# A change to a kernel

A Trainium2 kernel in raw Bass. Each change is traced through the code before it is run; then its result is given, and at the end why.

## The inputs

From the reference program:

~~~python
D_MODEL = 2048
BATCH = 1
SEQ = 256
DEPTH = 1
DEC_BATCH = 8
DEC_SEQ = 4
PAST_LEN = 2048
PAGE_SIZE = 128
MIX_WIDTH = D_MODEL
GLA_WIDTH = MIX_WIDTH // 2
GLA_HEADS = 4
GLA_DV = GLA_WIDTH // GLA_HEADS
GLA_DK = GLA_DV // 2
GLA_GATE_RANK = 16
GLA_TAU = 16.0
GLA_CHUNK = 16
MOBA_WIDTH = MIX_WIDTH - GLA_WIDTH
MOBA_HEADS = 8
MOBA_DH = MOBA_WIDTH // MOBA_HEADS
MOBA_BLOCK = 256
MOBA_TOPK = 3
MOBA_QBLOCK = 16
PEER_HEADS = 8
PEER_NKEYS = 128
PEER_EXPERTS = PEER_NKEYS * PEER_NKEYS
PEER_TOPK = 16
PEER_QDIM = 128
PEER_TOKEN_BLOCK = 128
PLE_DIM = 256
RMS_EPS = 1e-6
IN_WIDTHS = (GLA_HEADS * GLA_DK, GLA_HEADS * GLA_DK, GLA_WIDTH, GLA_WIDTH, GLA_GATE_RANK,
             MOBA_WIDTH, MOBA_WIDTH, MOBA_WIDTH)
IN_TOTAL = sum(IN_WIDTHS)
kernel_name = 'hymba_gla_moba_peer_decode_step'
_drawn_inputs = setup_inputs
def setup_inputs(seed: int = 0) -> dict:
    key = jax.random.key(seed)
    ks = jax.random.split(key, 24)
    n_pages = PAST_LEN // PAGE_SIZE
    n_used = DEC_BATCH * n_pages
    n_phys = n_used + (n_used + 3) // 4
    D = D_MODEL
    gla_k = GLA_HEADS * GLA_DK
    def nrm(k, shape, s=1.0):
        return s * jax.random.normal(k, shape, jnp.float32)
    return {
        'x_prompt': nrm(ks[0], (BATCH, SEQ, D)),
        'x_sample': nrm(ks[1], (DEC_BATCH, DEC_SEQ, D)),
        'cache_k': nrm(ks[2], (DEPTH, n_phys, PAGE_SIZE, MOBA_HEADS, MOBA_DH)),
        'cache_v': nrm(ks[3], (DEPTH, n_phys, PAGE_SIZE, MOBA_HEADS, MOBA_DH)),
        'state_gla': nrm(ks[4], (DEPTH, DEC_BATCH, GLA_HEADS, GLA_DK, GLA_DV)),
        'page_table': jax.random.permutation(ks[5], n_phys)[:n_used].reshape(DEC_BATCH, n_pages).astype(jnp.int32),
        'p_prompt': nrm(ks[6], (DEPTH, BATCH, SEQ, PLE_DIM)),
        'p_sample': nrm(ks[7], (DEPTH, DEC_BATCH, DEC_SEQ, PLE_DIM)),
        'g_mix': 1.0 + nrm(ks[8], (DEPTH, D), 0.1),
        'w_in': nrm(ks[9], (DEPTH, D, IN_TOTAL), D ** -0.5),
        'w_gate_up': nrm(ks[10], (DEPTH, GLA_GATE_RANK, gla_k), GLA_GATE_RANK ** -0.5),
        'b_gate': nrm(ks[11], (DEPTH, gla_k), 0.1),
        'g_gla_out': 1.0 + nrm(ks[12], (DEPTH, GLA_DV), 0.1),
        'w_out': nrm(ks[13], (DEPTH, MIX_WIDTH, D), MIX_WIDTH ** -0.5),
        'g_ffn': 1.0 + nrm(ks[14], (DEPTH, D), 0.1),
        'w_peer_q': nrm(ks[15], (DEPTH, D, PEER_HEADS * PEER_QDIM), D ** -0.5),
        'peer_sub_keys': nrm(ks[16], (DEPTH, PEER_HEADS, 2, PEER_NKEYS, PEER_QDIM // 2), (PEER_QDIM // 2) ** -0.5),
        'peer_u': nrm(ks[17], (DEPTH, PEER_EXPERTS, D), D ** -0.5),
        'peer_v': nrm(ks[18], (DEPTH, PEER_EXPERTS, D), PEER_HEADS ** -0.5),
        'w_ple_gate': nrm(ks[19], (DEPTH, D, D), D ** -0.5),
        'w_ple_proj': nrm(ks[20], (DEPTH, PLE_DIM, D), PLE_DIM ** -0.5),
        'g_final': 1.0 + nrm(ks[21], (D,), 0.1),
    }
def setup_inputs(seed=0):
    import zlib
    import numpy as np
    out = dict(_drawn_inputs(seed))
    spreads = {}
    factors = {}
    for name, (base, spread) in spreads.items():
        noise = np.random.default_rng([zlib.crc32(name.encode()), seed]).standard_normal(out[name].shape)
        drawn = base * np.exp(spread * noise) if base else spread * noise
        out[name] = __import__('jax').numpy.asarray(drawn.astype(out[name].dtype))
    for name, factor in factors.items():
        out[name] = (out[name] * factor).astype(out[name].dtype)
    return out
~~~

## The kernel

This version passes the check below. Parts that the changes do not touch are left out, as marked.

~~~python
from contextlib import ExitStack
import numpy as np
import concourse.bass as bass
from concourse import mybir
F32 = mybir.dt.float32
I32 = mybir.dt.int32
U32 = mybir.dt.uint32
ALU = mybir.AluOpType
ACT = mybir.ActivationFunctionType
AX = mybir.AxisListType
P = 128
D = 2048
KT = D // P
T = 256
DB, TQ = 8, 4
TS = DB * TQ
N = T + TS
PAST, PAGE = 2048, 128
NPG = PAST // PAGE
NBLK = PAST // 256
GH, GDK, GDV = 4, 128, 256
MH, DH = 8, 128
RANK = 16
# ... lines 24 to 30 left out
SCALE = float(DH) ** -0.5
QG, KG, RG, VG, QM, KM, VM = 0, 4, 8, 16, 24, 32, 40
OT = VG
NIN = 48
NMO = 24
GT3 = (NIN - NMO) // DB
NOUT, NPQ, NPLE = 16, 8, 16
SLOTS = 4
WT = KT * P
WS = WT + KT * RANK
# ... lines 41 to 51 left out
ZW = 32
class Link:
    def __init__(self, eng, sem):
        self.eng, self.sem, self.n, self.turn, self.per = eng, sem, 0, None, 0
    def count(self):
        return self.n if self.turn is None else self.turn * self.per + self.n
    def __call__(self, ins):
        self.n += 1
        ins.then_inc(self.sem, 1)
        self.eng.wait_ge(self.sem, self.count())
# ... lines 62 to 67 left out
def program(nc, A, O):
    ctx = ExitStack()
    with ctx:
        def sb(name, shape, dt=F32):
            return ctx.enter_context(nc.sbuf_tensor(name, shape, dt))
        def sem(name):
            return ctx.enter_context(nc.semaphore(name))
        xT = sb("xT", [P, KT, N])
        aT = sb("aT", [P, KT, N])
        wring = sb("wring", [P, SLOTS, WS])
        big = sb("big", [P, 28160])
        ident = sb("ident", [P, P])
# ... lines 80 to 82 left out
        states = sb("states", [P, 3, GH * GDV])
# ... lines 84 to 90 left out
        small = sb("small", [P, 64])
        ebend = sb("ebend", [P, GH, DB])
        qe = sb("qe", [P, GH, TS])
        tokb = sb("tokb", [TS, DB])
# ... lines 95 to 101 stand in the diff
        flata = aT[:, :, :].rearrange("p k n -> p (k n)")
        chunk = [r[:, i * GH * N:(i + 1) * GH * N].rearrange("p (h n) -> p h n", n=N)
                 for r in (flatx, flata) for i in range(4)]
        cumb, dist_e, eq, ek, qs, ks = chunk[0:6]
        osq = flatx[:, 0:8 * N].rearrange("p (j n) -> p j n", n=N)
        st = states[:, :, :].rearrange("p s c -> p (s c)")
        gatt, gatt_s, gatt_top = st[:, 0:1024], st[0:TS, 1024:1152], st[:, 1152:1664]
        gtmp, gtmp_s = st[:, 1664:2688], st[0:TS, 2688:2816]
        gsp = st[:, 1024:2048]
        pdist = flata[:, 2304:2688]
# ... lines 112 to 118 stand in the diff
        kendT = kflat[:, 5632:5632 + GH * N].rearrange("p (h n) -> p h n", n=N)
        pprobT = [kflat[:, 6784 + i * 384:7168 + i * 384] for i in range(2)]
        late = flatx[:, GH * N:]
        sbias, sprobT, so = (late[:, a:b] for a, b in ((0, 512), (1024, 1536), (1536, 2560)))
        sown = late[0:TS, 2560:2560 + DB * TS].rearrange("p (b k) -> p b k", k=TS)
        sownp, sownT = late[0:TS, 2816:2848], late[0:TS, 2848:2880]
        rows = late[:, 2880:3072]
        rowpair = [rows[:, i * TS:(i + 1) * TS] for i in range(2)]
# ... lines 127 to 132 stand in the diff
        psums = st[:, 848:848 + DB * (NPG // 4)]
        cnat = big[:, 0:3 * D].rearrange("p (t c) -> p t c", c=D)
        slot = [big[:, 2 * D + PH * N + k * D:2 * D + PH * N + (k + 1) * D] for k in range(8)]
        o = 10 * D + PH * N
        prod = big[:, o:o + D]
        o += D
        weight = big[:, o:o + 3 * P]
        o += 3 * P
        hid = big[:, o:o + 3 * P]
# ... lines 142 to 211 left out
        ps = ctx.enter_context(nc.psum_tensor("ps", [P, 8, 512], F32))
        epsc = small[:, 20:21]
        def sems(text):
            return [sem(n) for n in text.split()]
        subk_in = sem("subk_in")
        const_in, x_again, late_in, ple_in = sems("const_in x_again late_in ple_in")
        x_in = [sem(f"x_in{q}") for q in range(4)]
        sums_done, attn_in, gproj_free, gbank_free = sems("sums_done attn_in gproj_free gbank_free")
        gproj_in = [sem(f"gproj_in{j}") for j in range(GT3)]
        w_in = [sem(f"w_in{k}") for k in range(SLOTS)]
        w_slots_free = sem("w_slots_free")
        banks_free = sem("banks_free")
        ones_set, eps_set, gmix_in, raw_set = sems("ones_set eps_set gmix_in raw_set")
        squares, sum_sq, roots, normed, y_ready = sems("squares sum_sq roots normed y_ready")
        sq_added, emb_mm, emb_out = sems("sq_added emb_mm emb_out")
        z_done, z_out, gate_mm, gate_out, loga_ln = sems("z_done z_out gate_mm gate_out loga_ln")
        vt_done, vt_out = sems("vt_done vt_out")
        exps_in, exps_out = sems("exps_in exps_out")
        lev_in, lev_mm, lev_out = sems("lev_in lev_mm lev_out")
        kend_in, kexp_out, kend_t, kend_out = sems("kend_in kexp_out kend_t kend_out")
        og_mm, og_out, gs_mm, gs_out = sems("og_mm og_out gs_mm gs_out")
        state_in = [sem(f"state_in{i}") for i in range(2)]
        state_out, states_gone, vb_done, state_mm, state_new = sems("state_out states_gone vb_done state_mm state_new")
# ... lines 235 to 246 stand in the diff
        u_in = [sem(f"u_in{k}") for k in range(UR)]
        vt_in = [sem(f"vt_in{k}") for k in range(VR)]
        top_done, exp_done, late_idx, u_read, gelu_done, coef_done = sems("top_done exp_done late_idx u_read gelu_done coef_done")
        diag_set, pe_units, yn_out, yt_mm, yt_out = sems("diag_set pe_units yn_out yt_mm yt_out")
        sig_done, gate_done, el_done, sqr_done, ssq_mm, tile_mm = sems("sig_done gate_done el_done sqr_done ssq_mm tile_mm")
        pass_in = [sem(f"pass_in{k}") for k in range(3)]
        wple_in = ([(pass_in[p % 3], 16 * (p // 3 + 1)) for p in range(8)] +
                   [(w_in[k], (NMO + NOUT) // SLOTS * 16 + (64 if k < 2 else 0) + 16) for k in range(SLOTS)] +
                   [(x_in[k], 32) for k in range(4)])
        again_in = [sem(f"again_in{k}") for k in range(2)] + gproj_in
        again_at = [16, 16] + [DB * 16 + 16] * GT3
        sq_summed = sem("sq_summed")
        sample_step = sem("sample_step")
        dve_own, act_own, stored, kv_stored, waits_over = sems("dve_own act_own stored kv_stored waits_over")
        HS_OUT, HST_MM, HST_OUT, GATES_MM, GATES_OUT, HS_NEW, HS_SQ, SS_MM, SS_OUT, YS_READY = range(1, 11)
        block = ctx.enter_context(nc.Block())
# ... lines 263 to 268 stand in the diff
        turns = NU // UNITS
        heads = 2 * PH
        tops = [0, 1]
# ... lines 272 to 279 left out
        def _(sp):
# ... lines 281 to 285 left out
            sp.dma_start(gmix[:, :], A["g_mix"]).then_inc(gmix_in, 16)
            for k in range(SLOTS):
                sp.dma_start(wring[:, k, 0:WT], A["w_in"][k + NIN - NMO, :, :]).then_inc(w_in[k], 16)
            for dst, src in consts:
                sp.dma_start(dst, src).then_inc(const_in, 16)
            def weights(turn, width, src, first):
                for k in range(SLOTS):
                    sp.wait_ge(w_slots_free, (turn + first) * SLOTS + k + 1)
                    sp.dma_start(wring[:, k, 0:width], src[bass.ds(turn * SLOTS + k, 1), :, :]
                                 .rearrange("a p w -> p (a w)")).then_inc(w_in[k], 16)
# ... lines 296 to 312 stand in the diff
                             .rearrange("a p w -> p (a w)")).then_inc(gproj_in[j], 16)
            def moba_weights(i, k):
# ... lines 315 to 330 stand in the diff
                    for c in range(2):
# ... lines 332 to 348 stand in the diff
            for t, (lo, n) in enumerate(TT):
# ... lines 350 to 365 stand in the diff
            sp.dma_start(pdist, A["pdist"]).then_inc(late_in, 16)
            sp.wait_ge(pT_mm, DB)
            sp.dma_start(subk[:, :, :], A["subk"]).then_inc(subk_in, 16)
            weights(0, WT, A["w_out"], W_OUT)
            sp.wait_ge(kv_stored, 16 * 4)
            sp.wait_ge(og_done, 8)
            sp.dma_start(xT[:, :, :], A["xT"]).then_inc(x_again, 16)
            with sp.Fori(1, NOUT // SLOTS) as i:
                weights(i, WT, A["w_out"], W_OUT)
            for h in range(NPQ):
                if h < 2:
                    sp.wait_ge(w_slots_free, NMO + NOUT + h + 1)
                else:
                    sp.wait_ge(query_mm, h - 1)
                sp.dma_start(wring[:, h % 2, 0:WT], A["w_pq"][h, :, :]).then_inc(w_in[h % 2], 16)
# ... lines 381 to 383 left out
            sp.dma_start(pleT, A["pleT"]).then_inc(ple_in, 16)
            sp.wait_ge(top_done, tops.index(heads + PH - 1) + 1)
            for k in range(2):
                sp.dma_start(pnat[k], A["w_pp"][:, k, :]).then_inc(ple_in, 16)
            sp.dma_start(gfins, A["g_fins"]).then_inc(ple_in, 16)
            sp.dma_start(alike2, A["alike"]).then_inc(ple_in, 16)
            for p in range(NPLE):
# ... lines 391 to 400 left out
                sp.dma_start(homes[p], A["w_ple"][GATE_ORDER[p], :, :]).then_inc(wple_in[p][0], 16)
            for p in range(TRANSIENT):
                sp.wait_ge(pe_units, NU - VR + p + 1)
                sp.dma_start(again[p], A["w_ple"][GATE_ORDER[p], :, :]).then_inc(again_in[p], 16)
# ... lines 405 to 411 left out
        def _(pool):
            pool.memset(ones[:, :], 1.0).then_inc(ones_set, 1)
            def state_load(b, par):
                pool.dma_start(gstate[par], A["s0"][bass.ds(b, 1), :, :].rearrange("a p c -> p (a c)")).then_inc(state_in[par], 16)
            def state_store(b, par):
                pool.wait_ge(state_new, b + 1)
                then_plain(pool)
                pool.dma_start(O["s_new"][bass.ds(b, 1), :, :].rearrange("a p c -> p (a c)"), gstate[par]).then_inc(state_out, 16)
                pool.wait_ge(state_out, (b + 1) * 16)
                then_plain(pool)
            pool.wait_ge(sot_mm, DB)
# ... lines 423 to 441 left out
            def gather_v(j):
# ... lines 443 to 446 left out
                pool.indirect_dma_start(vring2[j % VR], None, A["vt"],
                                        bass.IndirectOffsetOnAxis(ap=eidx[:, j:j + 1], axis=0)).then_inc(vt_in[j % VR], 16)
# ... lines 449 to 466 left out
        def _(act):
            own = Link(act, act_own)
            for q in range(4):
                act.dma_start(xT[:, 4 * q:4 * q + 4, :], A["xT"][:, 4 * q:4 * q + 4, :]).then_inc(x_in[q], 16)
            def root(n):
                act.wait_ge(sum_sq, n)
                act.activation(rstd[:, :], ps[:, 7, 0:N], ACT.Sqrt, bias=epsc, scale=1.0 / D).then_inc(roots, 1)
            def copy_out(i, first, dst):
                for k in range(SLOTS):
                    act.wait_ge(w_slots_free, (i + first) * SLOTS + k + 1 + SLOTS)
                    act.activation(dst[:, bass.ds(i * SLOTS + k, 1), :].rearrange("p a n -> p (a n)"), ps[:, k, 0:N],
                                   ACT.Copy).then_inc(banks_free, 1)
            def value_out(m):
                t, q = (m % 6) // 2, m % 2
                lo, n = TT[t]
                act.wait_ge(vt_done, m + 1)
                act.activation(vnat[0:n, t, (2 * (m < 6) + q) * 512:(2 * (m < 6) + q + 1) * 512], ps[0:n, vbank[m], :], ACT.Copy).then_inc(vt_out, 1)
# ... lines 484 to 490 left out
            act.activation(zT, ps[:, 6, 0:N], ACT.Copy).then_inc(z_out, 1)
# ... lines 492 to 498 left out
            own(act.activation(ek, ek, ACT.Exp, scale=-1.0))
            act.activation(ek, ek, ACT.Ln, bias=1.0).then_inc(loga_ln, 1)
            act.wait_ge(banks_free, 2 * SLOTS)
            with act.Fori(1, NMO // SLOTS) as i:
                copy_out(i, 0, proj[:, NIN - NMO:NIN, :])
            for m in range(6):
# ... lines 505 to 511 stand in the diff
                act.activation(sownp, sownp, ACT.Exp, bias=small[0:TS, 16:17], accum_out=small[0:TS, 19:20]).then_inc(sx_done, 1)
            def probabilities_out(b):
# ... lines 514 to 536 stand in the diff
            act.activation(kendT, kendT, ACT.Exp).then_inc(kexp_out, 1)
            act.activation(qe[:, :, :], cumb[:, :, T:N], ACT.Exp).then_inc(kexp_out, 1)
            act.activation(ebend[:, :, :], cumb[:, :, T + TQ - 1:N:TQ], ACT.Exp).then_inc(kexp_out, 1)
            def decays(m):
                n = N if m < 2 else T
                act.wait_ge(exps_in, m + 1)
                act.activation(eq[:, :, 0:n], dist_e[:, :, 0:n], ACT.Relu, scale=-1.0)
                own(act.activation(ek[:, :, 0:n], dist_e[:, :, 0:n], ACT.Relu))
                act.activation(eq[:, :, 0:n], eq[:, :, 0:n], ACT.Exp, scale=-1.0)
                act.activation(ek[:, :, 0:n], ek[:, :, 0:n], ACT.Exp, scale=-1.0).then_inc(exps_out, 1)
            def prompt_exps(h):
# ... lines 548 to 550 left out
                act.activation(pbias[s], pdist, ACT.Copy, scale=2.0 ** (-8.0 * (h + 1) / MH)).then_inc(pb_done, 1)
                act.wait_ge(pq_s, h + 1)
                for q, (lo, n) in enumerate(((0, P), (P, 2 * P))):
                    act.activation(pprob[s][:, lo:lo + n], pprob[s][:, lo:lo + n], ACT.Exp, bias=small[:, 4 * s + q:4 * s + q + 1],
                                   accum_out=small[:, 8 + 4 * s + q:9 + 4 * s + q]).then_inc(pe_done, 1)
            def prompt_copies(h):
                act.wait_ge(pt_mm, h + 1)
                act.activation(pprobT[h % 2], ps[:, 7, 0:384], ACT.Copy).then_inc(pt_out, 1)
                act.wait_ge(po_mm, h + 1)
                act.activation(proj[:, OT + 8 + h, 0:T], ps[:, 7, 0:T], ACT.Copy).then_inc(po_out, 1)
            act.wait_ge(late_in, 16)
            for m in range(len(LEVELS) + 1):
                decays(m)
                if m == 0:
                    for t, (lo, n) in enumerate(TT):
                        act.wait_ge(kend_t, t + 1)
                        act.activation(kend[0:n, t, :], ps[0:n, 4 + t, :], ACT.Copy).then_inc(kend_out, 1)
# ... lines 568 to 571 left out
            for h in range(GH):
                act.wait_ge(og_out, 2 * h + 2)
                act.activation(osq[:, 2 * h:2 * h + 2, :], proj[:, OT + 2 * h:OT + 2 * h + 2, :], ACT.Square).then_inc(og_sq, 1)
            for h in range(GH):
                act.wait_ge(og_ssum, h + 1)
                act.activation(ek[:, h, :], ps[:, 6 + h % 2, 0:N], ACT.Sqrt, bias=epsc, scale=1.0 / GDV).then_inc(og_rt, 1)
# ... lines 578 to 580 left out
            act.activation(gsp[:, 512:1024], ps[:, 5, :], ACT.Copy).then_inc(gs_out, 1)
            def query_copied(h):
                act.wait_ge(query_mm, h + 1)
                act.activation(qpT[:, h, :], ps[:, h % 2, 0:N], ACT.Copy).then_inc(query_out, 1)
            def scores_copied(h):
                act.wait_ge(score_mm, h + 1)
                for hf in range(2):
                    act.activation(scores01[:, h, :, hf, :], ps[:, 2 + 2 * (h % 2) + hf, 0:2 * P].rearrange("p (t k) -> p t k", k=P),
                                   ACT.Copy).then_inc(score_out, 1)
            def turned(t):
                for q in range(4):
                    act.wait_ge(cn_mm, 4 * t + q + 1)
                    act.activation(cnat[:, t, q * 512:(q + 1) * 512], ps[:, 4 + q, :], ACT.Copy).then_inc(cn_out, 1)
# ... lines 594 to 630 left out
            def diagonals(a, b):
                for j in range(a, b):
# ... lines 633 to 636 left out
                    act.activation(diag[:, j % 4, 0:n], token[:, :], ACT.Copy, scale=coef[:, j:j + 1]).then_inc(diag_set, 1)
                    if j - 2 in EMB_AT[:-1]:
                        embedding_out(EMB_AT.index(j - 2))
            def natural_out(t):
                act.wait_ge(pe_units, (t + 1) * P)
                for c in range(4):
                    act.activation(ynat[t][:, c * 512:(c + 1) * 512], ps[:, 4 * t + c, :], ACT.Copy).then_inc(yn_out, 1)
# ... lines 644 to 677 left out
            act.activation(rstd[:, 0:T], ps[:, 3, 0:T], ACT.Sqrt, bias=epsc, scale=1.0 / D).then_inc(roots, 1)
# ... lines 679 to 681 left out
            act.activation(hs, ps[:, 0, :], ACT.Copy).then_inc(sample_step, 1)
            act.wait_ge(sample_step, HST_MM)
            act.activation(hsT, ps[:, 1, :], ACT.Copy).then_inc(sample_step, 1)
            act.wait_ge(sample_step, GATES_MM)
            act.activation(gates, ps[:, 2, :], ACT.Sigmoid).then_inc(sample_step, 1)
            act.wait_ge(sample_step, HS_NEW)
            act.activation(junk, hs, ACT.Square, accum_out=ssum).then_inc(sample_step, 1)
            act.wait_ge(sample_step, SS_MM)
# ... lines 690 to 697 stand in the diff
                pe.matmul(ps[:, 7, 0:N], ones[:, :], rstd[:, :], start=True, stop=True).then_inc(sum_sq, 1)
            def tiles(i, first, rhs, normed_first=None):
                for k in range(SLOTS):
                    pe.wait_ge(w_in[k], (i + first + 1) * 16)
                    pe.wait_ge(banks_free, (i + first) * SLOTS + k + 1)
                    for kt in range(KT):
                        if k == 0 and normed_first is not None:
                            pe.wait_ge(normed, normed_first + kt + 1)
                        mm = pe.matmul(ps[:, k, 0:N], wring[:, k, kt * P:(kt + 1) * P], rhs[:, kt, :],
                                       start=(kt == 0), stop=(kt == KT - 1))
                    mm.then_inc(w_slots_free, 1)
            for k in range(SLOTS):
# ... lines 710 to 717 left out
                mm.then_inc(w_slots_free, 1)
            pe.wait_ge(const_in, 16 * NCONST)
            pe.wait_ge(normed, KT)
            for kt in range(KT):
                c = kt % 4
                mm = pe.matmul(ps[c * ZW:(c + 1) * ZW, 6, 0:N], wz[:, kt, :], aT[:, kt, :], start=(kt < 4), stop=(kt >= KT - 4),
                               tile_position=(0, c * ZW), skip_group_check=True)
# ... lines 725 to 728 left out
            mm.then_inc(gate_mm, 1)
            tiles(1, 0, aT)
            def pages_scores(b, g, bank):
# ... lines 732 to 742 stand in the diff
                    pe.wait_ge(w_in[k], (i + 1) * 16)
                    pe.wait_ge(banks_free, i * SLOTS + k + 1)
                for kt in range(KT // 2 * half, KT // 2 * (1 + half)):
                    mm = pe.matmul(ps[:, k, 0:N], wring[:, k, kt * P:(kt + 1) * P], aT[:, kt, :], start=(kt == 0), stop=(kt == KT - 1))
                if half:
                    mm.then_inc(w_slots_free, 1)
            pe.wait_ge(gate_out, GH)
            with pe.Fori(2, NMO // SLOTS) as i:
# ... lines 751 to 754 left out
            def turn_value(m):
# ... lines 756 to 759 left out
                for f in range(4):
                    mm = pe.transpose(ps[0:n, vbank[m], f * P:(f + 1) * P], proj[:, (VM if m < 6 else VG) + 4 * q + f, lo:lo + n], ident[:, :])
                mm.then_inc(vt_done, 1)
            pe.wait_ge(banks_free, SLOTS + NMO)
            for m in range(6):
                turn_value(m)
            pe.wait_ge(vt_out, 6)
# ... lines 767 to 773 stand in the diff
                if b:
                    pe.wait_ge(rden_done, b)
                for a in range(2):
                    mm = pe.matmul(ps[0:TS, 2, a:NBLK:2], rowpair[a], psums[:, b * NG:(b + 1) * NG], start=True, stop=True)
                mm.then_inc(bsum_mm, 1)
            def masks_back(b):
                pe.wait_ge(sel_in, b + 1)
                for a in range(2):
                    mm = pe.matmul(ps[:, 2, 0:NG], torows[:, a * P:(a + 1) * P], s8[:, 40 + a:48:2], start=(a == 0), stop=(a == 1))
# ... lines 783 to 788 left out
            def maximum_back(b):
                pe.wait_ge(top_in, b + 1)
                pe.matmul(ps[:, 2, 0:1], torows[:, 2 * P:3 * P], s8[:, 48:49], start=True, stop=True).then_inc(top_mm, 1)
            def turn(b):
                pe.wait_ge(sx_done, 2 * b + 2)
                then_plain(pe)
                for g in range(NG):
                    pe.transpose(ps[:, 4, g * P:(g + 1) * P], kept[b][:, g * PAGE:(g + 1) * PAGE], ident[:, :])
                pe.transpose(ps[0:TS, 5, 0:TS], sownp, ident[0:TS, 0:TS]).then_inc(pT_mm, 1)
                pe.matmul(ps[:, 2, 0:1], alike, small[:, 17:18], start=True, stop=False)
                pe.matmul(ps[:, 2, 0:1], torows[:, 2 * P:3 * P], small[0:TS, 19:20], start=False, stop=True).then_inc(den_mm, 1)
            def gla_tile(b, j, second):
# ... lines 801 to 808 stand in the diff
            def values(b, g):
                if g == 0:
# ... lines 811 to 832 stand in the diff
                gla_tile(nxt, 0, 0)
                own_scores(nxt)
                block_sums(nxt)
# ... lines 836 to 850 left out
                turn(nxt)
                if b >= 0:
                    own_heads(b)
# ... lines 854 to 860 stand in the diff
            values(DB - 1, 2)
            turn_value(8)
            turn_value(9)
            values(DB - 1, 3)
# ... lines 865 to 871 stand in the diff
                if m == len(LEVELS) + 1:
                    for h in range(GH):
                        mm = pe.matmul(ps[:, 0, h * P:(h + 1) * P], k_[:, h, 0:P], q_[:, h, P:T], start=True, stop=True)
# ... lines 875 to 895 left out
            def prompt_scores(h):
# ... lines 897 to 899 left out
                pe.matmul(ps[:, 6, P:3 * P], proj[:, QM + h, P:T], proj[:, KM + h, 0:T], start=True, stop=True).then_inc(pq_mm, 1)
# ... lines 901 to 930 left out
            for j in range(8):
# ... lines 932 to 934 left out
                bank = 4 + j % 2
# ... lines 936 to 978 left out
            def head_scores(h):
# ... lines 980 to 984 left out
                for t in range(2):
                    for hf in range(2):
                        rows = slice(64 * hf, 64 * hf + 64)
# ... lines 988 to 990 left out
            def sample_scores():
                pe.wait_ge(score_out, 2 * PH)
                for q in range(4):
                    for f in range(4):
                        h, hf = 4 * (q % 2) + f, q // 2
                        rows = slice(64 * hf, 64 * hf + 64)
# ... lines 997 to 1030 left out
            def embedding(m):
# ... lines 1032 to 1036 left out
                bank = 1 + m % 3
# ... lines 1038 to 1121 left out
        def _(dve):
            own = Link(dve, dve_own)
            dve.memset(epsc, EPS).then_inc(eps_set, 1)
            def normalise(n, src, dst, gain, then):
                dve.wait_ge(roots, n)
                own(dve.reciprocal(rstd[:, :], rstd[:, :]))
                for kt in range(KT):
                    dve.scalar_tensor_tensor(out=dst[:, kt, :], in0=src[:, kt, :], scalar=gain[:, kt:kt + 1],
                                             in1=rstd[:, :], op0=ALU.mult, op1=ALU.mult).then_inc(then, 1)
# ... lines 1131 to 1134 left out
            for kt in range(KT):
                if kt % 4 == 0:
                    dve.wait_ge(x_in[kt // 4], 16)
                dve.tensor_scalar(raw[:, kt, :], xT[:, kt, :], gmix[:, kt:kt + 1], None, ALU.mult).then_inc(raw_set, 1)
# ... lines 1139 to 1143 left out
            dve.sem_inc(sq_added, 1)
            normalise(1, xT, aT, gmix, normed)
            for k in range(SLOTS):
                dve.wait_ge(w_slots_free, SLOTS + k + 1)
                dve.tensor_tensor(proj[:, NIN - NMO + k, :], ps[:, k, 0:N], rstd[:, :], ALU.mult).then_inc(banks_free, 1)
# ... lines 1149 to 1167 left out
            def queries(b):
                dve.tensor_copy(qpad.rearrange("p (h x) -> p h x", x=TS + TQ)[:, :, 0:TQ],
                                proj[:, QM:QM + MH, bass.ds(T + b * TQ, TQ)]).then_inc(qp_done, 1)
            def keep_scores(b):
                dve.wait_ge(k_free, (b + 1) * NG)
# ... lines 1173 to 1183 stand in the diff
                dve.wait_ge(bsum_mm, b + 1)
                own(dve.tensor_copy(bs, ps[0:TS, 2, 0:NBLK]))
                then_plain(dve)
# ... lines 1187 to 1191 left out
                for r in (1, 2):
                    own(dve.scalar_tensor_tensor(out=sel, in0=iot, scalar=idf[:, r:r + 1], in1=sel, op0=ALU.is_equal, op1=ALU.add))
                dve.tensor_scalar(sel, sel, -1.0, -NEG, ALU.add, ALU.mult).then_inc(sel_in, 1)
                dve.wait_ge(sel_mm, b + 1)
                s_ = kept[b].rearrange("q (g k) -> q g k", k=PAGE)
                own(dve.tensor_tensor(s_, s_, ps[:, 2, 0:NG].rearrange("q (g o) -> q g o", o=1).broadcast_to([P, NG, PAGE]), ALU.add))
                dve.tensor_reduce(psum8[:, 4:5], kept[b], AX.X, ALU.max).then_inc(max_in, 1)
                dve.wait_ge(max_mm, b + 1)
                own(dve.tensor_reduce(negmax, ps[0:TS, 2, 0:4], AX.X, ALU.max))
# ... lines 1201 to 1231 stand in the diff
                B = 2 << m
                n = N if m < 2 else T
                blocks = lambda a: a.rearrange("p (c x) -> p c x", x=B)
                for h in range(GH):
                    src = blocks(cumb[:, h, 0:n])
                    ins = dve.tensor_tensor(blocks(dist_e[:, h, 0:n]), src, src[:, :, B // 2 - 1:B // 2].broadcast_to([P, n // B, B]), ALU.subtract)
                ins.then_inc(exps_in, 1)
            def decayed(m):
# ... lines 1240 to 1242 left out
                dve.tensor_tensor(ks[:, :, 0:n], proj[:, KG:KG + 4, 0:n], ek[:, :, 0:n], ALU.mult).then_inc(lev_in, 1)
# ... lines 1244 to 1263 left out
            def own_values(b):
                dve.tensor_scalar(vb[b % 2], vnat[0:TS, 2, 0:1024], tokb[:, b:b + 1], None, ALU.mult).then_inc(vb_done, 1)
            def request_state(b):
                dve.wait_ge(state_mm, b + 1)
                dve.tensor_copy(proj[:, OT:OT + 8, T + b * TQ:T + (b + 1) * TQ], ps[:, 3, 0:8 * TQ].rearrange("p (j t) -> p j t", t=TQ))
                for h in range(GH):
                    s_ = gstate[b % 2][:, h * GDV:(h + 1) * GDV]
# ... lines 1271 to 1273 left out
            def prompt_scores(h):
# ... lines 1275 to 1281 left out
                dve.tensor_reduce(small[:, 4 * s + 1:4 * s + 2], pprob[s][:, P:3 * P], AX.X, ALU.max, negate=True).then_inc(pq_s, 1)
            def prompt_probabilities(h):
# ... lines 1284 to 1287 left out
                dve.tensor_scalar(pprob[s][:, P:3 * P], pprob[s][:, P:3 * P], small[:, 9 + 4 * s:10 + 4 * s], None, ALU.mult).then_inc(pp_done, 1)
# ... lines 1289 to 1490 left out
            for j in range(NPLE):
                dve.scalar_tensor_tensor(out=emb[:, j, :, :], in0=emb[:, j, :, :], scalar=gfin[:, j:j + 1], in1=pairs(rstd[:, 0:T]),
                                         op0=ALU.mult, op1=ALU.mult).then_inc(y_ready, 1)
# ... lines 1494 to 1496 left out
            dve.tensor_tensor(hs, hs, gates, ALU.add).then_inc(sample_step, 1)
            dve.wait_ge(sample_step, SS_OUT)
            own(dve.reciprocal(ssum, ssum))
            dve.scalar_tensor_tensor(out=hs, in0=hs, scalar=ssum, in1=gfins, op0=ALU.mult, op1=ALU.mult).then_inc(sample_step, 1)
# ... lines 1501 to 1505 left out
def _constants():
# ... lines 1507 to 1513 left out
    row = np.arange(P)[:, None]
    of_query = row % TS == np.arange(TS)
    pair = [of_query & (row // 64 == a) for a in range(2)]
    page = [of_query & (row // TS == j) for j in range(4)]
    tok = np.arange(TS)
    own = [np.where((tok // TQ == b) & (tok % TQ <= row_q), row_slope * (tok % TQ - row_q), NEG) for b in range(DB)]
    f = lambda a: np.ascontiguousarray(a, dtype=np.float32)
    return {
        "ident": f(np.eye(P)),
        "masks": f(np.stack(masks, 1)),
        "pdist": f(np.concatenate([dist[0][:, 0:P], dist[1]], 1)),
        "sbias": f(past),
        "sown": f(np.stack(own, 1)),
        "rows": f(np.concatenate(pair + page, 1)),
# ... lines 1528 to 1533 stand in the diff
    import concourse.bacc as bacc
    from concourse.bass_utils import run_bass_kernel_spmd
    x = {k: np.asarray(v) for k, v in inputs.items()}
    w_in = x["w_in"][0]
    c = np.cumsum([0, 512, 512, 1024, 1024, RANK, 1024, 1024, 1024])
    col = lambda i: w_in[:, c[i]:c[i + 1]]
    gain = lambda g: g.reshape(-1, P).T
    tokens = np.concatenate([x["x_prompt"].reshape(T, D), x["x_sample"].reshape(TS, D)])
    ple = np.concatenate([x["p_prompt"].reshape(T, PLE), x["p_sample"].reshape(TS, PLE)])
    arrays = {
# ... lines 1544 to 1547 left out
        "w_gu": np.tile(np.pad(x["w_gate_up"][0], ((0, ZW - RANK), (0, 0))), (4, 1)),
# ... lines 1549 to 1571 left out
    A = {k[3:]: nc.dram_tensor(k, v.shape, mybir.dt.from_np(v.dtype), kind="ExternalInput").ap() for k, v in arrays.items()}
# ... lines 1573 to 1583 left out
~~~

## The check

Each version is built for the chip and then run in the instruction-level simulator with its race detector on. The run must end, and the outputs must be finite and agree with the reference within bounds. A version can fail by a data race, a semaphore race, a deadlock, NaN or inf, wrong values, a read of memory that it has not written, or a refusal by the build. The simulator fills memory that was never written with NaN and refuses most reads of bytes that still belong to an earlier tile.

## Change 1, to the kernel above

~~~diff
--- before.py
+++ after.py
@@ -95,7 +95,6 @@
         fold = sb("fold", [P, TS])
         proj = big[:, 0:NIN * N].rearrange("p (j n) -> p j n", n=N)
         vnat = big[:, NIN * N:NIN * N + 3 * D].rearrange("p (t c) -> p t c", c=D)
-        kring = big[:, NIN * N + 3 * D:NIN * N + 3 * D + 8 * 1024].rearrange("p (g h k) -> p g h k", g=8, h=MH)
         kept = ([vnat[:, t, i * 512:(i + 1) * 512] for t in range(3) for i in range(2)] +
                 [subk[:, :, :].rearrange("p h k -> p (h k)")[:, i * 512:(i + 1) * 512] for i in range(2)])
         flatx = xT[:, :, :].rearrange("p k n -> p (k n)")
@@ -112,7 +111,11 @@
         pbias = [flata[:, 2688 + i * 384:3072 + i * 384] for i in range(2)]
         pprob = [flata[:, 3456 + i * 384:3840 + i * 384] for i in range(2)]
         kflat = big[:, NIN * N + 3 * D:NIN * N + 3 * D + 8 * 1024]
-        vpage = [kflat[:, r * 1024:(r + 1) * 1024] for r in range(8)]
+        kpage = ([big[:, r * 1024:(r + 1) * 1024] for r in range(6)] + [states[:, r, :] for r in (1, 2)] +
+                 [kflat[:, r * 1024:(r + 1) * 1024] for r in range(8)])
+        vmflat = big[:, VM * N:VM * N + 2 * 1024]
+        vpage = ([kflat[:, r * 1024:(r + 1) * 1024] for r in range(8)] + [vmflat[:, r * 1024:(r + 1) * 1024] for r in range(2)] +
+                 [states[:, r, :] for r in (1, 2)])
         gstate = [kflat[:, i * 1024:(i + 1) * 1024] for i in range(2)]
         vb = [kflat[0:TS, (2 + i) * 1024:(3 + i) * 1024] for i in range(2)]
         kend = kflat[:, 4096:4096 + 3 * 512].rearrange("p (t c) -> p t c", c=512)
@@ -127,6 +130,9 @@
         rowof = [rows[:, (2 + i) * TS:(3 + i) * TS] for i in range(4)]
         torows = late[0:TS, 3072:3072 + 3 * P]
         alike = st[:, 720:720 + P]
+        spread = late[:, 512:512 + 60 + MH]
+        ofhead = spread[:, 60:60 + MH]
+        onat = sprobT[0:2 * TS, :]
         qpad = st[:, 0:MH * 36]
         s8 = st[0:TS, 512:704]
         psum8 = st[:, 704:712]
@@ -235,12 +241,12 @@
         og_sq, og_ssum, og_rt, silu_done, og_done = sems("og_sq og_ssum og_rt silu_done og_done")
         pb_done, pq_mm, pq_s, pe_done, pp_done, pt_mm, pt_out, po_mm, po_out = sems(
             "pb_done pq_mm pq_s pe_done pp_done pt_mm pt_out po_mm po_out")
-        k_in = [sem(f"k_in{i}") for i in range(2)]
-        v_in = [sem(f"v_in{i}") for i in range(2)]
+        k_in = [sem(f"k_in{i}") for i in range(4)]
+        v_in = [sem(f"v_in{i}") for i in range(3)]
         k_free, v_free = sems("k_free v_free")
         kept_in, own_mm = sems("kept_in own_mm")
-        qp_done, sc_out, sx_done, rden_done, pT_mm, pT_out, pv_done, so_out, sot_mm, sot_out = sems(
-            "qp_done sc_out sx_done rden_done pT_mm pT_out pv_done so_out sot_mm sot_out")
+        qp_done, sc_out, sx_done, rden_done, pT_mm, pT_out, pv_done, so_out, sot_mm, sot_out, onat_out, onat_mm = sems(
+            "qp_done sc_out sx_done rden_done pT_mm pT_out pv_done so_out sot_mm sot_out onat_out onat_mm")
         bsum_mm, sel_in, sel_mm, max_in, max_mm, top_in, top_mm, den_mm = sems(
             "bsum_mm sel_in sel_mm max_in max_mm top_in top_mm den_mm")
         query_mm, query_out, score_mm, score_out, cn_mm, cn_out = sems("query_mm query_out score_mm score_out cn_mm cn_out")
@@ -263,6 +269,7 @@
         TT = [(0, P), (P, P), (T, TS)]
         NG = NPG // 4
         vbank = (0, 1, 2, 3, 0, 1, 0, 3, 4, 5, 0, 3)
+        gbank = (3, 0)
         W_OUT, W_PQ = NMO // SLOTS, (NMO + NOUT) // SLOTS
         n_pages = A["kT"].shape[0]
         tile_of = lambda j: min(j // P, 2)
@@ -296,17 +303,19 @@
             def k_pages(group, ring):
                 for pg in range(4):
                     page = sp.value_load(pages[0:1, bass.ds(group * 4 + pg, 1)], min_val=0, max_val=n_pages - 1)
-                    sp.dma_start(kring[:, ring * 4 + pg, :, :].rearrange("p h k -> p (h k)"),
+                    sp.dma_start(kpage[ring * 4 + pg],
                                  A["kT"][bass.ds(page, 1), :, :].rearrange("a p c -> p (a c)")).then_inc(k_in[ring], 16)
             def v_pages(group):
                 if group < 2:
                     sp.wait_ge(k_free, DB * NG - 1 + group)
+                elif group == 2:
+                    sp.wait_ge(vt_done, 6)
                 else:
-                    sp.wait_ge(v_free, group - 1)
+                    sp.wait_ge(v_free, group - 2)
                 for pg in range(4):
                     page = sp.value_load(pages[0:1, group * 4 + pg:group * 4 + pg + 1], min_val=0, max_val=n_pages - 1)
-                    sp.dma_start(vpage[(group % 2) * 4 + pg],
-                                 A["v"][bass.ds(page, 1), :, :].rearrange("a p c -> p (a c)")).then_inc(v_in[group % 2], 16)
+                    sp.dma_start(vpage[(group % 3) * 4 + pg],
+                                 A["v"][bass.ds(page, 1), :, :].rearrange("a p c -> p (a c)")).then_inc(v_in[group % 3], 16)
             def gla_weights(b, j):
                 sp.wait_ge(gproj_free, b * GT3 + j + 1)
                 sp.dma_start(wring[:, j, 0:WT], A["w_in"][bass.ds(b * GT3 + j, 1), :, :]
@@ -315,16 +324,21 @@
                 sp.wait_ge(w_slots_free, i * SLOTS + k + 1)
                 sp.dma_start(wring[:, k, 0:WT], A["w_in"][bass.ds(i * SLOTS + k + NIN - NMO, 1), :, :]
                              .rearrange("a p w -> p (a w)")).then_inc(w_in[k], 16)
-            for k in range(SLOTS):
-                moba_weights(1, k)
+            moba_weights(1, 0)
             sp.wait_ge(const_in, 16 * NCONST)
+            sp.wait_ge(sq_added, 1)
+            k_pages(0, 0)
+            moba_weights(1, 1)
+            k_pages(1, 1)
+            moba_weights(1, 2)
+            moba_weights(1, 3)
             sp.wait_ge(z_done, 1)
-            k_pages(0, 0)
-            k_pages(1, 1)
+            k_pages(2, 2)
+            k_pages(3, 3)
             for k in range(SLOTS):
                 moba_weights(2, k)
             sp.wait_ge(sums_done, 1)
-            for dst, src in ((sbias, "sbias"), (sown, "sown"), (rows, "rows"), (torows, "torows"), (alike, "alike")):
+            for dst, src in ((sbias, "sbias"), (sown, "sown"), (rows, "rows"), (torows, "torows"), (alike, "alike"), (spread, "spread")):
                 sp.dma_start(dst, A[src]).then_inc(attn_in, 16)
             with sp.Fori(2, NMO // SLOTS - 1) as i:
                 for k in range(SLOTS):
@@ -332,17 +346,18 @@
                         if c:
                             moba_weights(i + 1, k)
                         sp.wait_ge(k_free, i * 8 + (2 * k + c - 15))
-                        k_pages(i * 8 + (2 * k + c - 14), c)
+                        k_pages(i * 8 + (2 * k + c - 12), (2 * k + c) % 4)
             for k in range(SLOTS):
                 for c in range(2):
                     if c and k < GT3:
                         sp.wait_ge(w_slots_free, NMO + k + 1)
                         gla_weights(0, k)
-                    if k < SLOTS - 1:
+                    if k < 2:
                         sp.wait_ge(k_free, 24 + 2 * k + c + 1)
-                        k_pages(24 + 2 * k + c + 2, c)
-                    else:
-                        v_pages(c)
+                        k_pages(28 + 2 * k + c, (2 * k + c) % 4)
+            v_pages(0)
+            v_pages(1)
+            v_pages(2)
             for j in range(GT3):
                 gla_weights(1, j)
             sp.wait_ge(vt_out, 6)
@@ -350,16 +365,16 @@
                 sp.dma_start(O["v_new"][lo:lo + n, :], vnat[0:n, t, 1024:2048]).then_inc(kv_stored, 16)
             sp.dma_start(O["k_new"], proj[:, KM:KM + MH, :]).then_inc(kv_stored, 16)
             for b in range(DB):
-                v_pages(4 * b + 2)
+                v_pages(4 * b + 3)
                 if b + 2 < DB:
                     gla_weights(b + 2, 0)
-                v_pages(4 * b + 3)
                 if b + 1 < DB:
                     v_pages(4 * b + 4)
+                    v_pages(4 * b + 5)
                 if b + 2 < DB:
                     gla_weights(b + 2, 1)
                 if b + 1 < DB:
-                    v_pages(4 * b + 5)
+                    v_pages(4 * b + 6)
                 if b + 2 < DB:
                     gla_weights(b + 2, 2)
             sp.wait_ge(gproj_free, NIN - NMO + GT3)
@@ -505,7 +520,8 @@
                 value_out(m)
             def gla_out(b, j):
                 act.wait_ge(gproj_free, b * GT3 + j + 1 + GT3)
-                act.activation(proj[:, bass.ds(b * GT3 + j, 1), :].rearrange("p a n -> p (a n)"), ps[:, 3, 0:N], ACT.Copy).then_inc(gbank_free, 1)
+                act.activation(proj[:, bass.ds(b * GT3 + j, 1), :].rearrange("p a n -> p (a n)"), ps[:, gbank[(b * GT3 + j) % 2], 0:N],
+                               ACT.Copy).then_inc(gbank_free, 1)
             def probabilities(b):
                 act.wait_ge(sc_out, b + 1)
                 act.activation(kept[b], kept[b], ACT.Exp, bias=small[:, 16:17], accum_out=small[:, 17:18]).then_inc(sx_done, 1)
@@ -514,23 +530,13 @@
                 act.wait_ge(pT_mm, b + 1)
                 act.activation(sprobT, ps[:, 4, :], ACT.Copy).then_inc(pT_out, 1)
                 act.activation(sownT, ps[0:TS, 5, 0:TS], ACT.Copy).then_inc(pT_out, 1)
-            def attended_out(b):
-                act.wait_ge(pv_done, b + 1)
-                act.wait_ge(rden_done, b + 1)
-                act.activation(so[:, 0:512], ps[:, 6, :], ACT.Copy, scale=small[:, 18:19]).then_inc(so_out, 1)
-                act.activation(so[:, 512:1024], ps[:, 7, :], ACT.Copy, scale=small[:, 18:19]).then_inc(so_out, 1)
             for b in range(DB):
                 gla_out(b, 0)
                 gla_out(b, 1)
                 probabilities(b)
-                if b:
-                    attended_out(b - 1)
                 probabilities_out(b)
                 gla_out(b, 2)
-            for m in range(6, 10):
-                value_out(m)
-            attended_out(DB - 1)
-            for m in range(10, 12):
+            for m in range(6, 12):
                 value_out(m)
             act.activation(proj[:, RG:RG + 8, :], proj[:, RG:RG + 8, :], ACT.Silu).then_inc(silu_done, 1)
             act.wait_ge(kend_in, 1)
@@ -690,8 +696,8 @@
             act.activation(ssum, ps[:, 1, 0:1], ACT.Sqrt, bias=epsc, scale=1.0 / D).then_inc(sample_step, 1)
         @block.tensor
         def _(pe):
-            for s_, n in ((w_slots_free, SLOTS), (banks_free, SLOTS), (kept_in, 2), (sot_out, 1),
-                          (gproj_free, GT3), (gbank_free, 1)):
+            for s_, n in ((w_slots_free, SLOTS), (banks_free, SLOTS), (kept_in, 2),
+                          (gproj_free, GT3), (gbank_free, 2)):
                 pe.sem_inc(s_, n)
             def sum_squares(n):
                 pe.wait_ge(sq_added, n)
@@ -732,11 +738,11 @@
                 if g == 0:
                     pe.wait_ge(qp_done, b + 1)
                     pe.wait_ge(kept_in, b + 1)
-                pe.wait_ge(k_in[g % 2], (b * 2 + (g // 2 + 1)) * 64)
+                pe.wait_ge(k_in[g], (b + 1) * 64)
                 for h in range(MH):
                     for j in range(4):
                         mm = pe.matmul(ps[j * TS:(j + 1) * TS, bank, g * PAGE:(g + 1) * PAGE], qpad[:, h * TS:(h + 1) * TS],
-                                       kring[:, (g % 2) * 4 + j, h, :], start=(h == 0), stop=(h == MH - 1), tile_position=(0, j * TS))
+                                       kpage[g * 4 + j][:, h * PAGE:(h + 1) * PAGE], start=(h == 0), stop=(h == MH - 1), tile_position=(0, j * TS))
                 mm.then_inc(k_free, 1)
             def half_tile(i, k, half):
                 if not half:
@@ -767,7 +773,7 @@
             def own_scores(b):
                 pe.wait_ge(qp_done, DB + b + 1)
                 for h in range(MH):
-                    mm = pe.matmul(ps[0:TS, 0, 0:TS], qpad[:, h * TS:(h + 1) * TS], proj[:, KM + h, T:N], start=(h == 0), stop=(h == MH - 1))
+                    mm = pe.matmul(ps[0:TS, 5, 2 * TS:3 * TS], qpad[:, h * TS:(h + 1) * TS], proj[:, KM + h, T:N], start=(h == 0), stop=(h == MH - 1))
                 mm.then_inc(own_mm, 1)
             def block_sums(b):
                 pe.wait_ge(kept_in, b + 3)
@@ -801,8 +807,9 @@
                 if not second:
                     pe.wait_ge(gproj_in[j], (b + 1) * 16)
                     pe.wait_ge(gbank_free, b * GT3 + j + 1)
+                bank = gbank[(b * GT3 + j) % 2]
                 for kt in range(KT // 2 * second, KT // 2 * (1 + second)):
-                    mm = pe.matmul(ps[:, 3, 0:N], wring[:, j, kt * P:(kt + 1) * P], aT[:, kt, :],
+                    mm = pe.matmul(ps[:, bank, 0:N], wring[:, j, kt * P:(kt + 1) * P], aT[:, kt, :],
                                    start=(kt == 0), stop=(kt == KT - 1))
                 if second:
                     mm.then_inc(gproj_free, 1)
@@ -811,22 +818,24 @@
                     pe.wait_ge(pT_out, 2 * b + 2)
                     if b:
                         pe.wait_ge(so_out, 2 * b)
-                pe.wait_ge(v_in[g % 2], (b * 2 + g // 2 + 1) * 64)
+                pe.wait_ge(v_in[(4 * b + g) % 3], ((4 * b + g) // 3 + 1) * 64)
                 for c in range(2):
                     for j in range(4):
                         mm = pe.matmul(ps[j * TS:(j + 1) * TS, 6 + c, :], sprobT[:, g * P + j * TS:g * P + (j + 1) * TS],
-                                       vpage[4 * (g % 2) + j][:, c * 512:(c + 1) * 512], start=(g == 0), stop=(g == NG - 1 and j > 0),
+                                       vpage[4 * ((4 * b + g) % 3) + j][:, c * 512:(c + 1) * 512], start=(g == 0), stop=(g == NG - 1 and j != 2 + c),
                                        tile_position=(0, j * TS))
                 mm.then_inc(v_free, 1)
                 if g == NG - 1:
                     for c in range(2):
-                        mm = pe.matmul(ps[0:TS, 6 + c, :], sownT, vnat[0:TS, 2, 1024 + c * 512:1024 + (c + 1) * 512], start=False, stop=True)
+                        j = 2 + c
+                        mm = pe.matmul(ps[j * TS:(j + 1) * TS, 6 + c, :], sownT, vnat[0:TS, 2, 1024 + c * 512:1024 + (c + 1) * 512],
+                                       start=False, stop=True, tile_position=(0, j * TS))
                     mm.then_inc(pv_done, 1)
             def own_heads(b):
                 pe.wait_ge(so_out, 2 * b + 2)
-                pe.wait_ge(sot_out, b + 1)
-                for h in range(MH):
-                    mm = pe.matmul(ps[:, 1, TS + h * TQ:TS + (h + 1) * TQ], so[:, h * DH:(h + 1) * DH], fold[:, h * TQ:(h + 1) * TQ], start=True, stop=True)
+                for c in range(2):
+                    mm = pe.matmul(ps[c * TS:(c + 1) * TS, 1, :], spread[:, 28 - b * TQ:60 - b * TQ], so[:, c * 512:(c + 1) * 512],
+                                   start=(b == 0), stop=(b == DB - 1), tile_position=(0, c * TS), skip_group_check=True)
                 mm.then_inc(sot_mm, 1)
             for b in range(-1, DB - 1):
                 nxt = b + 1
@@ -854,7 +863,7 @@
                 gla_tile(nxt, 2, 1)
             values(DB - 1, 0)
             values(DB - 1, 1)
-            pe.wait_ge(gbank_free, 1 + NIN - NMO)
+            pe.wait_ge(gbank_free, 2 + NIN - NMO)
             pe.wait_ge(pT_out, 2 * DB)
             turn_value(6)
             turn_value(7)
@@ -865,7 +874,12 @@
             turn_value(10)
             turn_value(11)
             own_heads(DB - 1)
-            pe.wait_ge(sot_out, DB + 1)
+            pe.wait_ge(onat_out, 1)
+            for h in range(MH):
+                mm = pe.matmul(ps[:, 2, h * TS:(h + 1) * TS], onat[:, (h % 4) * DH:(h % 4 + 1) * DH], ident[0:2 * TS, (h // 4) * TS:(h // 4 + 1) * TS],
+                               start=True, stop=True)
+            mm.then_inc(onat_mm, 1)
+            pe.wait_ge(sot_out, 1)
             def level(m):
                 pe.wait_ge(lev_in, m + 1)
                 q_, k_ = (qs, ks) if m else (proj[:, QG:QG + 4, :], proj[:, KG:KG + 4, :])
@@ -1173,11 +1187,21 @@
                 bank = ps[:, 4 + b % 2, :]
                 dve.tensor_reduce(psums[:, b * NG:(b + 1) * NG], bank.rearrange("q (g k) -> q g k", k=PAGE), AX.X, ALU.add)
                 dve.scalar_tensor_tensor(out=kept[b], in0=bank, scalar=SCALE, in1=sbias, op0=ALU.mult, op1=ALU.add).then_inc(kept_in, 1)
+            def attended(b):
+                dve.wait_ge(pv_done, b + 1)
+                dve.wait_ge(rden_done, b + 1)
+                if b:
+                    dve.wait_ge(sot_mm, b)
+                for c in range(2):
+                    dve.scalar_tensor_tensor(out=so[:, c * 512:(c + 1) * 512].rearrange("p (h k) -> p h k", k=DH),
+                                             in0=ps[:, 6 + c, :].rearrange("p (h k) -> p h k", k=DH), scalar=small[:, 18:19],
+                                             in1=ofhead[:, 4 * c:4 * c + 4].rearrange("p (h o) -> p h o", o=1).broadcast_to([P, 4, DH]),
+                                             op0=ALU.mult, op1=ALU.mult).then_inc(so_out, 1)
             def softmax(b):
                 dve.wait_ge(own_mm, b + 1)
                 if b:
                     dve.wait_ge(pT_mm, b)
-                own(dve.scalar_tensor_tensor(out=sownp, in0=ps[0:TS, 0, 0:TS], scalar=SCALE, in1=sown[:, b, :], op0=ALU.mult, op1=ALU.add))
+                own(dve.scalar_tensor_tensor(out=sownp, in0=ps[0:TS, 5, 2 * TS:3 * TS], scalar=SCALE, in1=sown[:, b, :], op0=ALU.mult, op1=ALU.add))
                 if b + 1 < DB:
                     queries(b + 1)
                 own(dve.tensor_reduce(ownmax, sownp, AX.X, ALU.max))
@@ -1201,31 +1225,29 @@
                 dve.tensor_scalar(negmax, negmax, ownmax, -1.0, ALU.max, ALU.mult).then_inc(top_in, 1)
                 dve.wait_ge(top_mm, b + 1)
                 dve.tensor_copy(small[:, 16:17], ps[:, 2, 0:1]).then_inc(sc_out, 1)
+                if b:
+                    attended(b - 1)
                 dve.wait_ge(den_mm, b + 1)
-                if b:
-                    dve.wait_ge(so_out, 2 * b)
                 dve.reciprocal(small[:, 18:19], ps[:, 2, 0:1]).then_inc(rden_done, 1)
-            def heads_out(b):
-                dve.wait_ge(sot_mm, b + 1)
-                dve.tensor_copy(proj[:, OT + 8:OT + 16, bass.ds(T + b * TQ, TQ)],
-                                ps[:, 1, TS:2 * TS].rearrange("p (h t) -> p h t", t=TQ)).then_inc(sot_out, 1)
             dve.wait_ge(banks_free, 3 * SLOTS)
             queries(0)
-            dve.wait_ge(attn_in, 80)
+            dve.wait_ge(attn_in, 96)
             for b in range(DB):
                 keep_scores(b)
                 queries((b + 1) % DB)
             for b in range(DB):
                 softmax(b)
-                if b:
-                    heads_out(b - 1)
-            heads_out(DB - 1)
+            attended(DB - 1)
+            dve.wait_ge(sot_mm, DB)
+            dve.tensor_copy(onat, ps[0:2 * TS, 1, :]).then_inc(onat_out, 1)
+            dve.wait_ge(onat_mm, 1)
+            dve.tensor_copy(proj[:, OT + 8:OT + 16, T:N], ps[:, 2, 0:MH * TS].rearrange("p (h t) -> p h t", t=TS)).then_inc(sot_out, 1)
             for h in range(GH):
                 dve.tensor_scalar(kendT[:, h, 0:T], cumb[:, h, 0:T], -1.0, cumb[:, h, T - 1:T], ALU.mult, ALU.add)
                 b_ = cumb[:, h, T:N].rearrange("p (b x) -> p b x", x=TQ)
                 ins = dve.tensor_tensor(kendT[:, h, T:N].rearrange("p (b x) -> p b x", x=TQ), b_[:, :, TQ - 1:TQ].broadcast_to([P, DB, TQ]), b_, ALU.subtract)
             ins.then_inc(kend_in, 1)
-            dve.wait_ge(gbank_free, 1 + NIN - NMO)
+            dve.wait_ge(gbank_free, 2 + NIN - NMO)
             dve.tensor_scalar(proj[:, QG:QG + 4, :], proj[:, QG:QG + 4, :], float(GDK) ** -0.5, None, ALU.mult).then_inc(lev_in, 1)
             dve.wait_ge(lev_in, 1)
             def distances(m):
@@ -1528,6 +1550,7 @@
         "torows": f(np.concatenate([pair[0].T, pair[1].T, of_query.T], 1)),
         "alike": f(row % TS == row.T % TS),
         "tokb": f(tok[:, None] // TQ == np.arange(DB)),
+        "spread": f(np.concatenate([np.arange(60) == 28 + row % TQ, row % TS // TQ == np.arange(MH)], 1)),
         "fold": f(np.arange(P)[:, None] % TS == tok),
     }
 def kernel(**inputs):
~~~

### Trace

1. Hunks in order.
 - `kring` goes. `kpage` has 16 slots: big[0:6144], states 1 and 2, and kflat 0..7. `vpage` has 12: kflat 0..7, two in the VM tiles, and states 1 and 2.
 - `spread`, `ofhead` and `onat` are views of `late`.
 - `k_in` has 4 semaphores and `v_in` 3; `onat_out` and `onat_mm` are new; `gbank = (3, 0)`.
 - SP: new waits for the V groups, an earlier K prefetch, a sixth `attn_in` DMA, and new loop offsets.
 - ACT: `gla_out` reads alternating banks; `attended_out` moves to DVE.
 - PE: `gbank_free` starts at 2; `own_scores` moves from bank 0 to bank 5, columns 64:96; the own-value product moves to row blocks 2+c; `own_heads` accumulates in bank 1; one final turn goes through bank 2.
 - DVE: `attended`, the `onat` copy and the final copy to `proj`. Host: the `spread` array.

2. K ring. Groups 0..3 fill slots 0..3. In the Fori, i=2, k=0, c=0 waits `k_free` 1 and loads group 4 into slot 0. At k=3, c=1 it waits 8 and loads group 11 into slot 3. At i=4 the last wait is 24, for group 27, whose slot held group 23. The tail waits 25..28 for groups 28..31. `k_in[g]` reaches (b+1)*64 with one group in flight per slot. The thresholds equal the old ones, so no new cycle arises. This closes.

3. Early K writes. Slots 0 and 1 are written after `sq_added` 1 and one or two finished tiles, before `z_done`. Are `raw`, the squares or `wz` in big[0:6144] or states 1 and 2? Their definitions are left out, so nothing is concluded. `gla_out(0, 0)` overwrites tile 0 only after PE finished tile (0,0), which follows every page score in PE order.

4. V ring. Group 0 takes kflat 0..3, last used by K group 30: `k_free` 31. Group 1 waits 32. Group 2 writes big 11520:13568, the VM tiles. `vt_done` 6 covers all eight VM tiles for three token blocks, and states 1 and 2 are covered by the earlier wait for 32. Group 3 waits `v_free` 1, group 4 waits 2, group 31 waits 29; each reuses the slot of the group three before it. SP loads 4b+3, then 4b+4, +5, +6, ending at 31. PE waits ((4b+g)//3+1)*64: for group 3, 128 on `v_in[0]`. Correct.

5. Is there a deadlock with `gla_weights(b + 2, 0)` between V loads? It waits for tile (b+1,0), in PE's iteration b. `values(b, 3)` needs group 4b+3, issued before it after `v_free` 4b+1. Groups 4b to 4b+2 wait at most for `v_free` 4b and tile (b,1), both from the previous iteration. No cycle.

6. `attended(b-1)` runs in `softmax(b)` after `sc_out`. It waits `pv_done` b, `rden_done` b and `sot_mm` b-1. The values of b-1 precede `turn(b)`, `own_heads(b-2)` is an iteration back, and the reciprocal is earlier on DVE. `own_heads(b-1)` waits `so_out` 2b, two per request. The last one waits 16, given by `attended(DB - 1)`. Closed.

7. Arithmetic. Row 32j+4h+t keeps head h through `ofhead`. `spread[:, 28-4b:60-4b]` has its one at column 28+t, so the output row is 4b+t; the sum over j folds the quarters and the sum over h leaves one head per column block. Bank 1 accumulates with start only at b=0, in separate quadrants for c=0 and c=1; rows of other requests receive zero. `onat` is [64,512]; `ident[0:64, (h//4)*32:...]` selects the c block, giving [128,32] per head in 256 columns of bank 2. `onat` overwrites `sprobT` after `sot_mm` 8. The own-value product adds to block 2+c, whose stop was withheld by `j != 2 + c`. The values are right. The [128,68] host array matches its view, and `attn_in` 96 is six DMAs.

8. Gate banks. Tile n waits `gbank_free` n+1 with 2 given at the start, so n-1 tiles are copied out, tile n-2 included. Bank reuse by the tiles is safe, and the final count 26 agrees. In the old count, tile 3(b+1) needed all 3(b+1) copies, including `gla_out(b, 2)`, which follows `probabilities_out(b)` on ACT. Now it needs 3b+2 copies, so `gla_out(b, 1)` suffices.

9. Who relied on that? `own_scores(b+1)` now writes `ps[0:TS, 5, 2 * TS:3 * TS]`. ACT's `probabilities_out(b)` reads `ps[0:TS, 5, 0:TS]`: same bank, same quadrant 0. For b=0, PE issues `turn(0)`, `gla_tile(0, 2, 1)`, `gla_tile(1, 0, 0)`, `own_scores(1)`. Its waits are:
 - `gproj_in[0]` 32: weights, loaded after tile (0,0).
 - `gbank_free` 4: starts at 2, plus `gla_out(0,0)` and `gla_out(0,1)`; ACT does both before `probabilities(0)`.
 - `qp_done` 10: `queries(1)` inside `softmax(0)`, before the exponentials.
 None implies `pT_out`.

10. Could another wait order it? `pe.wait_ge(pT_out, 2 * b + 2)` is in `values(b, 0)`, and the loop body begins with `gla_tile(nxt, 0, 0)`, `own_scores(nxt)`, `block_sums(nxt)` back to back. For a middle b=3, `own_heads(2)` adds only `so_out` 6, from DVE. SP's V and weight waits carry `v_free` and `gproj_free`, neither after ACT's copy of request 3. No path orders ACT's read before PE's write, for b = 0..6.

11. The columns are disjoint (0:32 against 64:96), so the two share no byte. The Trainium skill's page on PSUM says a TensorE write and a ScalarE read on one bank and quadrant collide even at disjoint columns, and asks for guarding by bank. In time, PE has sixteen gate matmuls between the turn and `own_scores`, against two short ACT copies, so an actual overlap is unlikely. A detector that works by order and bank reports it; one that works by bytes or by measured overlap does not.

12. Neighbouring bank 5 uses. `own_scores(0)` follows `qp_done` 9, issued on DVE after `keep_scores(7)` read bank 5. `turn(b+1)` follows the `pT_out` wait of `values(b, 0)`. DVE's read of 64:96 in `softmax(b)` precedes `sx_done` and thus `turn(b)`. These three are closed. Bank 0: `turn_value(4)` is covered by `vt_out` 6, and the later turns by `gbank_free` 26.

13. Weighing. Rings, counts and algebra hold. The one fault on printed lines is the lost ordering between ACT's read of bank 5 and `own_scores` of the next request, first met at b=0. The order is missing on every schedule, but whether it is reported depends on bank granularity. The forecast is a PSUM bank conflict, with real doubt because the bytes are disjoint and the timing is wide.

Verdict before the run: it fails with a data race (chance of passing: 46 in 100).

### Result

The version failed with a data race.

~~~text
PsumBankConflict: PSUM bank conflict (core 0): PE WRITE(ps) and the earlier Activation READ(ps) both use PSUM bank 5, partitions 0-31, and nothing orders them: the earlier instruction is Activation instruction #50 and engine PE is only synchronized with Activation instructions through #48.
Prior Instruction I-6359 : ACT Activation out=[dt.float32@xT_set+4000:[[4608, 32], [1, 32]]] in=[dt.float32@ps_set+2560:[[4096, 32], [1, 32]], 0, 1, 0] func=ActivationFunctionType.Copy  update:S[pT_out]++1
Current Instruction I-8486 :  PE Matmult wait:S[qp_done]>=10 out=[dt.float32@ps_set+2624:[[4096, 32], [1, 32]]] in=[dt.float32@big_set+9472:[[28160, 128], [1, 32]], dt.float32@states_set:[[3072, 128], [1, 32]]] start_tensor_calc=True stop_tensor_calc=False tile_size=(128, 32) tile_position=(0, 0) 
~~~

## Trying a fix

Steps 9 to 11 found this: `pT_out`, Activation #50, is the `sownT` copy from bank 5, and the PE write waiting `qp_done` 10 is `own_scores(1)`, synchronized only through #48. A repair must make `own_scores(b)` itself wait for `pT_out` 2b.

~~~diff
--- before.py
+++ after.py
@@ -773,4 +773,6 @@
             def own_scores(b):
                 pe.wait_ge(qp_done, DB + b + 1)
+                if b:
+                    pe.wait_ge(pT_out, 2 * b)
                 for h in range(MH):
                     mm = pe.matmul(ps[0:TS, 5, 2 * TS:3 * TS], qpad[:, h * TS:(h + 1) * TS], proj[:, KM + h, T:N], start=(h == 0), stop=(h == MH - 1))
~~~

Both ACT copies of request b-1 now precede the bank 5 write of `own_scores(b)`, and through `own_mm` the DVE read too. Those copies need only `turn(b - 1)` and earlier PE work, so no cycle arises; `values(b - 1, 0)` already waits for the same count. The remaining risk is a later fault that the early stop hid: the V slots, the bank 1 accumulation, or the final turn through bank 2. The printed orderings there hold, so passing is more likely than not. Chance of passing: 77 in 100.

The patched version failed with a data race.

~~~text
RaceCondition: Single-core race (core 0)
WRITE(small) without proper synchronization with prior op READ(small) which is DVE instruction #128, but this WRITE is only synchronized with DVE instructions through #126.
Prior Instruction I-13055 : DVE TensorScalarPtr out=[dt.float32@xT_set+3200:[[4608, 128], [1, 512]]] in=[dt.float32@ps_set+3584:[[4096, 128], [1, 512]], dt.float32@small_set+18:[[64, 128], [1, 1]], dt.float32@xT_set+1728:[[4608, 128], [1, 4], [0, 128]]] op0=AluOpType.mult reverse0=False op1=AluOpType.mult reverse1=False apply_transpose=False is_tensor_scalar_addr=False is_scalar_tensor_tensor=True is_tensor_tensor_scan=False negate_second_output=False  update:S[so_out]++1
Current Instruction I-13057 : DVE Reciprocal wait:S[den_mm]>=2 out=[dt.float32@small_set+18:[[64, 128], [1, 1]]] in=[dt.float32@ps_set+1024:[[4096, 128], [1, 1]]]  update:S[rden_done]++1
~~~

### A second try, on top of the first

The bank 5 conflict of the first try no longer shows; a second fault that it hid does. DVE's read is #128, the second product of `attended(0)`, with `small[:, 18:19]` as its scalar. The write is the reciprocal in `softmax(1)`, waiting `den_mm` 2 and synchronized with DVE only through #126. Program order on DVE is no synchronization, and `den_mm` descends from `sc_out`, signalled before `attended(0)`. The change moved the products from ACT to DVE and dropped `dve.wait_ge(so_out, 2 * b)`, which kept the old denominator until its readers were done. A repair must wait for both products of request b-1 before the reciprocal. Their `so_out` count is then exactly 2b. The other views that `attended` reads or writes have waits through PE at the printed places.

~~~diff
--- before.py
+++ after.py
@@ -1231,4 +1231,6 @@
                     attended(b - 1)
                 dve.wait_ge(den_mm, b + 1)
+                if b:
+                    dve.wait_ge(so_out, 2 * b)
                 dve.reciprocal(small[:, 18:19], ps[:, 2, 0:1]).then_inc(rden_done, 1)
             dve.wait_ge(banks_free, 3 * SLOTS)
~~~

`attended(b - 1)` raises `so_out` to 2b before the wait in DVE's own order, so the wait cannot block on anything new, and it covers both reads of `small[:, 18:19]`. Later increments come after the wait on the same engine. The final `onat` and `proj` copies, and the reuse of `spread` by the distances, are ordered by `sot_mm` and `onat_mm`. A further hidden fault in the V ring or the tail remains possible, but none is found. Chance of passing: 83 in 100.

The patched version passed the check.

The run of the second try shows that the two waits together pass the check; the second wait was not run alone, and the patched version was not run on a chip. The patch cures both faults. It gives up the overlap of `own_scores(b)` with ACT's copies of request b-1. The "must" of the first try is too strict: that wait could also stand before `gla_tile(nxt, 0, 0)`, which would hold back more. The first try's "The remaining risk" left out `small[:, 18:19]`, where the next fault lay.

## Why change 1 failed

Two rules decide the case. The first comes from the message and the Trainium skill's page on PSUM: two engines on one bank and quadrant need an order, even at disjoint columns. Before the change `own_scores` wrote bank 0, and the `gbank_free` count, started at 1, held PE behind `gla_out(b, 2)` and so behind ACT's copies.

The second comes from the run of the first try: for the detector, a write that follows a read of the same bytes on DVE still needs a wait that follows the read, directly or through another engine, or an explicit drain between the two. Before the change the products ran on ACT, and the reciprocal waited for their `so_out`. The change dropped that wait when it moved them to DVE. Whether a chip would let the reciprocal spoil those reads was not run.

On a chip an overlap in bank 5 would raise `PSUM_COLLISION` and could spoil data; whether the sixteen gate matmuls in between always keep the two apart was not run.

The trace in hindsight. Steps 8 to 10 decided the first fault: the looser `gbank_free` count, then the three waits before `own_scores(1)`. The first run settles the doubt of steps 11 and 13: the detector reports a missing order by bank and partitions, without shared bytes. Step 1 lists the move of `attended_out` to DVE but not the dropped `dve.wait_ge(so_out, 2 * b)`. Step 6 ends in "Closed" without asking whether `attended(b - 1)` has finished reading `small[:, 18:19]` before the next reciprocal rewrites it. The run of the first try shows that it has not been made to, so "The one fault on printed lines" in step 13 is false: there were two. Recounted: 4 = 2 + 2 for `gbank_free`, 8 + 1 + 1 = 10 for `qp_done`, and 8 + 8 gate matmuls in between. Step 3 left open what lies in the early K pages; the patched version passed with them. Step 5's place for `values(b, 3)`, step 6's place for the values of b-1 and step 12's `pT_out` wait ahead of `turn(b+1)` rest on loop lines that are left out.

To carry over. When a change moves a matmul output into a PSUM bank and quadrant that another engine uses, or loosens a wait that kept the two apart, as a larger starting credit does, check that some remaining wait before the write still follows that use, disjoint columns notwithstanding. When it moves a reader onto the engine that later rewrites the operand, as here onto DVE, check that some wait before the rewrite still follows the read, directly or through another engine, or that an explicit drain stands between the two: for such a pair the detector does not take program order in their place.
